# Transformer block with attention, gated recurrence and routed mixture of experts

A Trainium2 kernel in Tile, and a series of changes to it. Each change is traced through the code, then its result is given.

The kernel runs one block on 256 rows of width 2048: dense projections, attention and a gated recurrence, a merge, an output projection with residual, a router, and 32 experts of capacity 64. In `product`, weights arrive through four `ring` buffers, are split into high and low parts, and three TensorE matmuls per contraction block and row tile accumulate in PSUM, while `next_ada` adds one step of the modulation vectors per unit. In `experts`, weight tiles take turns over the tags `ring`, `t8` and `ring2` in the order of `ring_order`, and one-hot matrices gather rows into `xg` tiles and scatter results into `z`. A conditional `overflow` block recomputes every expert on all rows for those beyond capacity. Tile derives all waits and gives each tile a slot of its tag at its first write, so slot counts decide what can be live together.

## The inputs

The reference program's inputs, by name, type and shape:

~~~text
x: float32 [1, 256, 2048]
c: float32 [1, 2048]
positions: int32 [1, 256]
w_ada: float32 [1, 2048, 12288]
b_ada: float32 [1, 12288]
g_norm1: float32 [1, 2048]
w_in: float32 [1, 2048, 10312]
g_head: float32 [1, 8, 128]
hg_lower_bounds: float32 [2, 1024]
w_attn_up: float32 [1, 1024, 2048]
w_hgrn_up: float32 [1, 1024, 2048]
w_out: float32 [1, 2048, 2048]
g_norm2: float32 [1, 2048]
w_router_group: float32 [1, 2048, 4]
b_router_group: float32 [1, 4]
w_router_expert: float32 [1, 2048, 32]
b_router_expert: float32 [1, 32]
w_exp_gate: float32 [1, 32, 2048, 512]
w_exp_up: float32 [1, 32, 2048, 512]
w_exp_down: float32 [1, 32, 512, 2048]
g_final: float32 [2048]
~~~

## The kernel

This version passes the check below. Parts that the changes do not touch are left out, as marked.

~~~python
from contextlib import ExitStack
import numpy as np
import concourse.bass as bass
from concourse import mybir
F32 = mybir.dt.float32
F32R = mybir.dt.float32r
I32 = mybir.dt.int32
AF = mybir.ActivationFunctionType
OP = mybir.AluOpType
AX = mybir.AxisListType
PSUM = bass.MemoryType.PSUM
D = 2048
S = 256
KT = D // 128
EPS = 1e-6
ATT_SCALE = 128 ** -0.5
IDX_SCALE = 512 ** -0.5
TOPK = 64
NEG = -1.0e30
LOWEST = -3.0e38
TAKEN = -3.3e38
C_HQ, C_HF, C_HI, C_HOG, C_GA, C_GH = 2120, 3144, 4168, 5192, 6216, 8264
N_EXP, CAP, FF = 32, 64, 512
R2 = 6
def _two_pi():
    parts, rest = [], 2 * np.pi
    for _ in range(2):
        m, e = np.frexp(rest)
        p = float(np.ldexp(np.floor(m * 4096), e - 12))
        parts.append(p)
        rest -= p
    return parts + [float(np.float32(rest))]
TWO_PI = _two_pi()
K_ID, K_IOTA, K_KEEP = 0, 128, 192
K_U, K_V, K_SU, K_NC, K_INV, K_CH, K_N = 192, 320, 448, 576, 704, 800, 802
def constants():
    k = np.zeros((128, K_N), np.float32)
    i = np.arange(128)
    same = (i[:, None] // 64) == (i[None, :] // 64)
    k[:, K_ID:K_ID + 128] = np.eye(128)
    k[:, K_U:K_U + 128] = same & (i[:, None] <= i[None, :])
    k[:, K_V:K_V + 128] = same & (i[:, None] > i[None, :])
    k[:, K_SU:K_SU + 128] = i[:, None] < i[None, :]
    k[:, K_NC:K_NC + 128] = i[None, :] > i[:, None]
    for c0, dim in ((K_INV, 128), (K_INV + 64, 64)):
# ... lines 46 to 50 left out
class Block:
    def __init__(self, nc, tc, a, tap=None):
        self.nc, self.tc, self.a = nc, tc, a
        self.tap = tap or (lambda name, ap: None)
        with ExitStack() as ctx:
            self.ctx = ctx
            self.cst = ctx.enter_context(tc.tile_pool(name="cst", bufs=1))
            self.big = ctx.enter_context(tc.tile_pool(name="big", bufs=1))
            self.psum = ctx.enter_context(tc.tile_pool(name="ps", bufs=1, space=PSUM))
            self.n = 0
            self.sec = "a"
            with tc.tile_pool(name="dense", bufs=1, reuse_waits="tile") as self.dn:
# ... lines 63 to 69 left out
            with tc.tile_pool(name="moe", bufs=1, reuse_waits="tile") as self.moe:
                self.experts()
    def name(self, s):
        self.n += 1
        return f"{self.sec}_{s}{self.n}"
    def t8(self, shape, dt=F32):
        return self.big.tile(shape, dt, name=self.name("t8"), tag="t8", bufs=8)
    def t2(self, shape, dt=F32, tag="t2"):
        return self.dn.tile(shape, dt, name=self.name("t2"), tag=tag, bufs=25)
    def t1(self, shape, dt=F32):
        return self.dn.tile(shape, dt, name=self.name("t1"), tag="t1", bufs=6)
    def sm(self, shape, dt=F32):
        n = int(np.prod(shape[1:]))
        return self.dn.tile(shape, dt, name=self.name("sm"), tag="sm" if n <= 32 else "smm", bufs=40 if n <= 32 else 8)
    def keep(self, shape, dt=F32):
        return self.cst.tile(shape, dt, name=self.name("c"))
    def keepd(self, shape, dt=F32):
        return self.dn.tile(shape, dt, name=self.name("d"))
    def step(self, n=1):
        sec = self.sec
        for _ in range(n):
            while self.side:
                try:
                    next(self.side[0])
                    break
                except StopIteration:
                    self.side.pop(0)
        self.sec = sec
    def acc(self):
        return self.psum.tile([128, 512], F32, name=self.name("acc"), tag="acc", bufs=4)
    def misc(self):
        return self.psum.tile([128, 512], F32, name=self.name("ps"), tag="misc", bufs=3)
    def adabank(self):
        return self.psum.tile([128, 512], F32, name=self.name("ada"), tag="ada", bufs=1)
    def unit(self, src, shape):
        t = self.big.tile(shape, F32, name=self.name("u"), tag="ring", bufs=4)
        self.nc.sync.dma_start(t, src)
        return t
    def rsqrt(self, v, n):
# ... lines 109 to 115 left out
        for _ in range(3):
            if n <= 2:
                for i in range(n):
                    nc.vector.scalar_tensor_tensor(t[:, i:i + 1], y[:, i:i + 1], v[:, i:i + 1], y[:, i:i + 1],
                                                   op0=OP.mult, op1=OP.mult)
            else:
                nc.vector.tensor_mul(t[:, :n], y, y)
                nc.vector.tensor_mul(t[:, :n], t[:, :n], v)
# ... lines 124 to 126 left out
    def mean_eps(self, ss, n):
        v = self.sm([128, 32])
        self.nc.vector.tensor_scalar(v[:, :ss.shape[-1]], ss, 1.0 / n, EPS, op0=OP.mult, op1=OP.add)
        return v[:, :ss.shape[-1]]
    def split_psum(self, ps, hi, lo, scale=1.0):
        nc = self.nc
        nc.scalar.activation(hi, ps, AF.Copy, scale=scale)
        if scale == 1.0:
            nc.vector.tensor_sub(lo, ps, hi.bitcast(F32))
        else:
            nc.vector.scalar_tensor_tensor(lo, ps, scale, hi.bitcast(F32), op0=OP.mult, op1=OP.subtract)
    def split_w(self, raw, n):
        nc = self.nc
        hi = self.dn.tile([128, 2, n], F32R, name=self.name("wr"), tag="wr", bufs=3)
        lo = self.dn.tile([128, 2, n], F32R, name=self.name("wl"), tag="wl", bufs=3)
        nc.scalar.activation(hi, raw, AF.Copy)
        nc.vector.tensor_sub(lo, raw, hi.bitcast(F32))
        return hi, lo
    def product(self, src, nk, c0, n, left, ps):
        nc = self.nc
        v = src.rearrange("(j p) c -> p j c", p=128)
        for u in range(nk // 4):
            raw = self.unit(v[:, 4 * u:4 * u + 4, c0:c0 + n], [128, 4, n])
            for q in range(2):
                hi, lo = self.split_w(raw[:, 2 * q:2 * q + 2, :], n)
                for jj in range(2):
                    j = 4 * u + 2 * q + jj
                    for t in range(2):
                        lr, ll = left(j, t)
                        self.three(ps[t][:, :n], lr, ll, hi[:, jj, :], lo[:, jj, :], j == 0, j == nk - 1)
            self.next_ada()
            self.step()
    def three(self, out, lr, ll, hi, lo, start, stop):
        mm = self.nc.tensor.matmul
        mm(out, lr, hi, start=start, stop=False)
        mm(out, lr, lo, start=False, stop=False)
        mm(out, ll, hi, start=False, stop=stop)
    def prepare(self):
# ... lines 165 to 169 left out
        crow = self.dn.tile([16, 128], F32, name="crow")
        nc.sync.dma_start(crow, a["c"].rearrange("o (r f) -> (o r) f", f=128))
        nc.sync.dma_start(k, a["consts"][:, 0:K_KEEP])
        rows = self.dn.tile([128, 128], F32, name="rows")
# ... lines 174 to 177 left out
        for t in range(2):
            x = self.t8([128, D])
            (nc.sync, nc.scalar)[t].dma_start(x, a["x"][0, t * 128:(t + 1) * 128, :])
            self.xt.append(x)
        q.dma_start(kd, a["consts"][:, K_KEEP:])
        grow = self.dn.tile([16, 128], F32, name="grow")
# ... lines 184 to 202 left out
        self.ca = ca
        self.mod = {n: self.keep([128, 16]) for n in ("sc2", "sh2", "gt1", "gt2")}
        self.ada_i = 0
        cpad = self.keepd([128, 16, 32])
# ... lines 207 to 216 left out
        nc.vector.tensor_scalar(self.bsc[:, 16:], cols[:, 64:80], 1.0, None, op0=OP.add)
        self.yT = [self.t8([128, 8, 256]) for _ in range(2)]
        s1 = self.sm([128, 2])
        for t in range(2):
# ... lines 221 to 259 left out
    def ada_turn(self, ps):
        nc = self.nc
        part = self.t2([128, 512])
        nc.scalar.activation(part, ps, AF.Copy)
        tp = self.misc()
        for i in range(4):
            nc.tensor.transpose(tp[:, i * 128:(i + 1) * 128], part[:, i * 128:(i + 1) * 128], self.ident)
        return tp.rearrange("p (i c r) -> p i c r", i=4, c=4)
    def next_ada(self):
        if self.ada_i == 64:
            return
        part, j = divmod(self.ada_i, KT)
        self.ada_i += 1
        name, base = (("sc2", 64), ("sh2", 48), ("gt1", 32), ("gt2", 80))[part]
        if j == 0:
            self.ada_ps = self.adabank()
        w = self.unit(self.a["w_ada"][0, j * 128:(j + 1) * 128, 128 * base:128 * base + D], [128, D])
        for c in range(4):
            self.nc.tensor.matmul(self.ada_ps[32 * c:32 * c + 32, :], self.cpad[:, j, :], w[:, 512 * c:512 * c + 512],
                                  start=j == 0, stop=j == KT - 1, skip_group_check=True)
        if j == KT - 1:
            v = self.ada_turn(self.ada_ps)
            add = self.bsc[:, 16:32] if name == "sc2" else self.cols[:, base:base + 16]
            out = self.mod[name].rearrange("p (c i) -> p i c", c=4)
            self.nc.vector.tensor_add(out, v[:, :, :, 0], add.rearrange("p (c i) -> p i c", c=4))
    def first_columns(self):
# ... lines 286 to 288 left out
        va = a["w_ada"][0].rearrange("(j p) c -> p j c", p=128)
        self.hr = [self.t8([128, 8, 256], F32R) for _ in range(2)]
        self.hl = [self.t8([128, 8, 256], F32R) for _ in range(2)]
        self.zi = [self.dn.tile([128, 584], F32, name=self.name("zi"), tag="zi", bufs=2) for _ in range(2)]
        cols = [(0, 512), (512, 512), (1024, 512), (1536, 292), (1828, 292), (2120, 512), (2632, 512)]
        z = [[None] * 7 for _ in range(2)]
        bank = {}
        def ada_block(g, u):
# ... lines 297 to 303 left out
            for i in range(4):
                j = 4 * q + i
                r = 64 * b + 32 * (i % 2)
                nc.tensor.matmul(ps[r:r + 32, :], self.cpad[:, j, :], w[:, i, :], start=j < 2, stop=j >= KT - 2,
                                 skip_group_check=True)
        for u in range(8):
            ada_block(0, u)
        for g in range(4):
            ps = bank[g]
            v = self.ada_turn(ps)[:, :, :, 0]
            G = self.sm([128, 4, 2])
# ... lines 315 to 321 left out
            for i in range(4):
# ... lines 323 to 325 left out
                nc.vector.tensor_scalar(h, self.yT[j // 8][:, j % 8, :], G[:, i, 0:1], G[:, i, 1:2], op0=OP.mult, op1=OP.add)
                nc.scalar.activation(hr, h, AF.Copy)
                nc.vector.tensor_sub(hl, h, hr.bitcast(F32))
            for c, (c0, n) in enumerate(cols):
# ... lines 330 to 338 left out
                for t in range(2):
                    if g == 0:
                        if n == 512:
                            z[t][c] = self.t2([128, 512])
                        else:
                            z[t][c] = self.zi[t][:, c0 - 1536:c0 - 1536 + n]
                        nc.scalar.activation(z[t][c], acc[t][:, :n], AF.Copy)
                    else:
                        nc.vector.tensor_add(z[t][c], z[t][c], acc[t][:, :n])
                        if g == 3 and c >= 5:
# ... lines 349 to 357 left out
    def left_h(self, j, t):
        s = slice(t * 128, (t + 1) * 128)
        return self.hr[j // 8][:, j % 8, s], self.hl[j // 8][:, j % 8, s]
# ... lines 361 to 400 left out
    def attention(self):
# ... lines 402 to 424 left out
        for t in range(2):
# ... lines 426 to 429 left out
            q = self.t2([128, 512])
            nc.scalar.activation(q, ps, AF.Copy)
            iqT.append(q)
            yield
            self.sec = "att"
        bias = []
        for t in range(2):
# ... lines 437 to 440 left out
            for h in range(8):
# ... lines 442 to 447 left out
                if h == 0:
                    nc.vector.tensor_scalar(sc[:, :nk], r[:, :nk], w[:, 0:1], None, op0=OP.mult)
                else:
                    nc.vector.scalar_tensor_tensor(sc[:, :nk], r[:, :nk], w[:, h:h + 1], sc[:, :nk], op0=OP.mult, op1=OP.add)
            yield
# ... lines 453 to 467 left out
        for t in range(2):
            self.rope(self.zkv[t][:, 0:256], 2, 64, t, 0)
            ps = self.misc()
            for g in range(2):
                nc.tensor.transpose(ps[:, g * 128:(g + 1) * 128], self.zkv[t][:, g * 128:(g + 1) * 128], self.ident)
            nc.scalar.activation(kT[:, :, t * 128:(t + 1) * 128], ps[:, :256].rearrange("p (g s) -> p g s", g=2), AF.Copy)
            yield
            self.sec = "att"
        self.yaT = [self.t8([128, 8, 256], F32R) for _ in range(2)]
        for t in range(2):
            nk = 128 * (t + 1)
            for g in range(2):
# ... lines 480 to 484 left out
                qT = self.t2([128, 512])
                nc.scalar.activation(qT, ps, AF.Copy)
                P = []
                for i2 in range(2):
# ... lines 489 to 495 left out
                    L = self.t2([128, 2, 256])
# ... lines 497 to 511 left out
                for b in range(t + 1):
# ... lines 513 to 515 left out
                    pT = self.t2([128, 512])
                    nc.scalar.activation(pT, ps, AF.Copy)
                    nc.tensor.matmul(out, self.zkv[b][:, 256 + g * 128:256 + (g + 1) * 128], pT, start=b == 0, stop=b == t)
                s = slice(t * 128, (t + 1) * 128)
# ... lines 520 to 524 left out
    def dense_columns(self, c0):
        ps = [self.acc(), self.acc()]
        self.product(self.a["w_in"][0], KT, c0, 512, self.left_h, ps)
        return ps
    def gate2(self, dst, ps, tmp):
        self.nc.scalar.activation(tmp, ps, AF.Tanh, scale=0.5)
        self.nc.vector.scalar_tensor_tensor(dst, tmp, 1.0, ps, op0=OP.add, op1=OP.mult)
    def middle_columns(self):
# ... lines 533 to 537 left out
        for hh in range(2):
            AB = []
            for i in range(2):
                ps = self.misc()
                self.spread(self.lbc[:, 8 * i + 4 * hh:8 * i + 4 * hh + 4], ps)
                x = self.t2([128, 512])
                nc.scalar.activation(x, ps, AF.Copy)
                AB.append(x)
            A, B = AB
# ... lines 547 to 554 left out
            for t in range(2):
                v = self.t2([128, 512])
                nc.scalar.activation(v, ps[t], AF.Copy)
                self.v[t][hh] = v
        self.hog_columns()
# ... lines 560 to 576 left out
    def heads(self, x):
        return x.rearrange("p (h d) -> p h d", d=128)
    def hgrn(self):
# ... lines 580 to 584 left out
        for i in range(2):
            m = self.t2([128, 4, 128])
            nc.gpsimd.memset(m, 0.0)
            attm.append(m)
        self.yhT = [self.t8([128, 8, 256], F32R) for _ in range(2)]
        state = [None, None]
        late = []
        for hh in range(2):
            for t in range(2):
# ... lines 594 to 616 left out
                T = []
                for src in (qd, kd):
                    ps = self.misc()
                    for h in range(4):
                        nc.tensor.transpose(ps[:, h * 128:(h + 1) * 128], src[:, h * 128:(h + 1) * 128], self.ident)
                    d = self.t2([128, 4, 128])
                    nc.scalar.activation(d, self.heads(ps), AF.Copy)
                    T.append(d)
                qdT, kdT = T
# ... lines 626 to 636 left out
                for c in range(2):
# ... lines 638 to 650 left out
                    if st is None:
                        nc.vector.tensor_copy(new, self.heads(up))
                    else:
                        for h in range(4):
                            nc.vector.scalar_tensor_tensor(new[:, h, :], st[:, h, :], dec[:, h, c:c + 1],
# ... lines 656 to 659 left out
                on = self.t2([128, 4, 128])
                nc.scalar.activation(on, self.heads(o), AF.Copy)
                s2 = self.t2([128, 4, 128])
                nc.vector.tensor_mul(s2, on, on)
# ... lines 664 to 681 left out
        self.tap("yhT", self.yhT[0].bitcast(F32))
    def spread(self, col, ps):
        nc = self.nc
        dg = self.t2([128, 512])
        for i in range(4):
            nc.vector.tensor_scalar(dg[:, i * 128:(i + 1) * 128], self.ident, col[:, i:i + 1], None, op0=OP.mult)
        nc.tensor.matmul(ps, self.ones, dg, start=True, stop=True)
    def gates(self):
        self.sec = "gate"
        self.sig = [[None] * 8 for _ in range(2)]
        for c in range(8):
            ps = self.dense_columns(C_GA + 512 * c)
            for t in range(2):
                g = self.t2([128, 512])
                self.nc.scalar.activation(g, ps[t], AF.Tanh, scale=0.5)
                self.sig[t][c] = g
    def left_of(self, pair):
        def left(j, t):
            s = slice(t * 128, (t + 1) * 128)
            return pair[0][:, j, s], pair[1][:, j, s]
        return left
    def left_m(self, j, t):
        s = slice(t * 128, (t + 1) * 128)
        return self.mT[j // 8][0][:, j % 8, s], self.mT[j // 8][1][:, j % 8, s]
    def merge(self):
        self.sec = "up"
        nc, a = self.nc, self.a
        self.sec = "up"
        self.mT = [[self.t8([128, 8, 256], F32R) for _ in range(2)] for _ in range(2)]
        for c in range(4):
            for k, (w, left) in enumerate((("w_attn_up", self.yaT), ("w_hgrn_up", self.yhT))):
# ... lines 713 to 726 left out
    def router_weights(self):
        nc, a = self.nc, self.a
        q = nc.gpsimd
        wr = self.keepd([128, KT, 36])
        q.dma_start(wr[:, :, 0:4], a["w_router_group"][0].rearrange("(j p) e -> p j e", p=128))
        q.dma_start(wr[:, :, 4:36], a["w_router_expert"][0].rearrange("(j p) e -> p j e", p=128))
        br = self.keepd([128, 36])
        q.dma_start(br[:, 0:4], a["b_router_group"].to_broadcast([128, 4]))
        q.dma_start(br[:, 4:36], a["b_router_expert"].to_broadcast([128, 32]))
        self.wr, self.br = wr, br
        self.rev = self.keepd([128, 8])
        nc.vector.tensor_scalar(self.rev, self.k[:, K_IOTA:K_IOTA + 8], -1.0, 8.0, op0=OP.mult, op1=OP.add)
    def router_bias(self):
        nc = self.nc
        sh2, G2 = self.mod["sh2"], self.mod["sc2"]
        nc.vector.tensor_mul(G2, G2, self.cols[:, 112:128])
        tr = self.sm([128, 36])
        nc.vector.tensor_scalar(tr, self.wr[:, 0, :], sh2[:, 0:1], None, op0=OP.mult)
        for j in range(1, KT):
            nc.vector.scalar_tensor_tensor(tr, self.wr[:, j, :], sh2[:, j:j + 1], tr, op0=OP.mult, op1=OP.add)
        ps = self.misc()
        nc.tensor.matmul(ps[:, 0:36], self.ones, tr, start=True, stop=True)
        nc.vector.tensor_add(self.br, self.br, ps[:, 0:36])
        nc.vector.tensor_mul(self.wr, self.wr, G2[:, :, None].to_broadcast([128, KT, 36]))
    def project(self):
        self.sec = "out"
        nc, a = self.nc, self.a
        self.router_bias()
        self.x2 = [self.t8([128, D]) for _ in range(2)]
        ss = [self.sm([128, 4]) for _ in range(2)]
        rt = self.misc()
        for c in range(4):
            s = slice(512 * c, 512 * c + 512)
            gp = self.misc()
            self.spread(self.mod["gt1"][:, 4 * c:4 * c + 4], gp)
            gt = self.t2([128, 512])
            nc.scalar.activation(gt, gp, AF.Copy)
            ps = [self.acc(), self.acc()]
            self.product(a["w_out"][0], KT, 512 * c, 512, self.left_m, ps)
            x2 = []
            for t in range(2):
                x = self.t2([128, 512])
                nc.gpsimd.dma_start(x, a["x"][0, t * 128:(t + 1) * 128, s])
                x2.append(self.x2[t][:, s])
                nc.vector.tensor_mul(x2[t], ps[t], gt)
                nc.vector.tensor_add(x2[t], x2[t], x)
                scr = self.t2([128, 512])
                nc.scalar.activation(scr, x2[t], AF.Square, accum_out=ss[t][:, c:c + 1])
            for t in range(2):
                tp = self.misc()
                for i in range(4):
                    nc.tensor.transpose(tp[:, i * 128:(i + 1) * 128], x2[t][:, i * 128:(i + 1) * 128], self.ident)
                xT = self.t2([128, 512])
                if t:
                    nc.vector.tensor_copy(xT, tp)
                else:
                    nc.scalar.activation(xT, tp, AF.Copy)
                for i in range(4):
                    nc.tensor.matmul(rt[:, 64 * t:64 * t + 36], xT[:, i * 128:(i + 1) * 128], self.wr[:, 4 * c + i, :],
                                     start=c == 0 and i == 0 and t == 0, stop=c == 3 and i == 3, skip_group_check=True)
        rstd = self.keep([128, 2])
# ... lines 788 to 794 left out
    def route(self, rt):
        self.sec = "route"
        nc = self.nc
        V = nc.vector
        T = lambda n, m: self.sm([128, n, m])
# ... lines 800 to 806 left out
        def first(v, r, n):
            mx, eq, m = T(r, 1), T(r, n), T(r, 1)
            V.tensor_reduce(mx, v, axis=AX.X, op=OP.max)
            V.tensor_tensor(eq, v, mx.to_broadcast([128, r, n]), op=OP.is_equal)
            V.tensor_mul(eq, eq, self.rev[:, None, 0:n].to_broadcast([128, r, n]))
            V.tensor_reduce(m, eq, axis=AX.X, op=OP.max)
            V.tensor_tensor(eq, eq, m.to_broadcast([128, r, n]), op=OP.is_equal)
            return mx, eq
# ... lines 815 to 843 left out
        pos = self.misc()
        su = self.SU
        nc.tensor.matmul(pos[:, 0:32], su, sel[:, 0, :], start=True, stop=True)
        nc.tensor.matmul(pos[:, 32:64], su, sel[:, 1, :], start=False, stop=False, skip_group_check=True)
        nc.tensor.matmul(pos[:, 32:64], self.ones, sel[:, 0, :], start=False, stop=True, skip_group_check=True)
        self.pos = self.keep([128, 2, 32])
        V.scalar_tensor_tensor(self.pos, pos[:, 0:64].rearrange("p (t e) -> p t e", t=2), 1.0, sel, op0=OP.add, op1=OP.mult)
        V.tensor_scalar(self.pos, self.pos, -1.0, None, op0=OP.add)
        self.over = self.keep([128, 2, 32])
        V.tensor_scalar(self.over, self.pos, float(CAP) - 0.5, None, op0=OP.is_gt)
        cnt = self.sm([128, 1])
        V.tensor_reduce(cnt, self.over.rearrange("p t e -> p (t e)"), axis=AX.X, op=OP.add)
        V.tensor_mul(self.over, self.over, self.comb)
        ps = self.misc()
        nc.tensor.matmul(ps[:, 0:1], self.ones, cnt, start=True, stop=True)
        self.flag = self.keep([128, 1], I32)
        V.tensor_copy(self.flag, ps[:, 0:1])
        self.tap("pos", self.pos)
        self.tap("comb", self.comb)
        for t in range(2):
            self.tap(f"x2{t}", self.x2[t])
    def room(self, shape):
        tag, pool = self.ring_order[self.ring_i % len(self.ring_order)]
        self.ring_i += 1
        bufs = {"ring": 4, "t8": 8, "ring2": R2}[tag]
        return pool.tile(shape, F32, name=self.name("u"), tag=tag, bufs=bufs)
    def slot(self, src, shape):
        t = self.room(shape)
        self.nc.sync.dma_start(t, src)
        return t
    def mt(self, shape, tag, bufs):
        return self.moe.tile(shape, F32, name=self.name(tag), tag=tag, bufs=bufs)
    def experts(self):
        self.sec = "moe"
        nc, a = self.nc, self.a
        V = nc.vector
        mm = nc.tensor.matmul
        self.ring_i = 0
        self.ring_order = [("ring", self.big)] * 4 + [("t8", self.big)] * 4 + [("ring2", self.moe)] * R2
        self.z = [self.t8([128, D]) for _ in range(2)]
        gt2 = self.moe.tile([128, D], F32, name="gt2")
        for c in range(4):
            ps = self.rows_of(self.mod["gt2"][:, 4 * c:4 * c + 4])
            V.tensor_copy(gt2[:, 512 * c:512 * c + 512], ps)
        iota = self.k[:, K_IOTA:K_IOTA + CAP]
        wg = a["w_exp_gate"][0].rearrange("e (j p) f -> e p j f", p=128)
        wu = a["w_exp_up"][0].rearrange("e (j p) f -> e p j f", p=128)
        wd = a["w_exp_down"][0].rearrange("e (j p) d -> e p j d", p=128)
        for g4 in range(N_EXP // 4):
            P = []
            for t in range(2):
                p = self.mt([128, 4, CAP], "P", 4)
                for i in range(4):
                    e = 4 * g4 + i
                    V.tensor_scalar(p[:, i, :], iota, self.pos[:, t, e:e + 1], self.rstd[:, t:t + 1], op0=OP.is_equal, op1=OP.mult)
                P.append(p.rearrange("p e s -> p (e s)"))
            xg = []
            if g4:
                self.gather(P, xg, KT)
            for pr in range(2):
                e0 = 4 * g4 + 2 * pr
                gT = []
                for i in range(2):
                    e = e0 + i
                    sl = slice((2 * pr + i) * CAP, (2 * pr + i + 1) * CAP)
                    gu = self.acc()
                    for u in range(4):
                        wgu = [self.slot(w[e, :, 4 * u:4 * u + 4, :], [128, 4, FF]) for w in (wg, wu)]
                        self.gather(P, xg, 4 * u + 4)
                        for jj in range(4):
                            j = 4 * u + jj
                            for k in range(2):
                                mm(gu[64 * k:64 * k + 64, :], xg[j][:, sl], wgu[k][:, jj, :], start=j == 0, stop=j == KT - 1,
                                   skip_group_check=True)
                    gs = self.mt([128, FF], "gu", 2)
                    V.tensor_copy(gs, gu)
                    ps = self.misc()
                    for f in range(4):
                        nc.tensor.transpose(ps[:, f * 128:(f + 1) * 128], gs[:, f * 128:(f + 1) * 128], self.ident)
                    v = ps.rearrange("p (f s) -> p f s", f=4)
                    si = self.mt([128, 4, CAP], "si", 2)
                    nc.scalar.activation(si, v[:, :, 0:CAP], AF.Silu)
                    h = self.mt([128, 4, CAP], "hT", 4)
                    V.tensor_mul(h, si, v[:, :, CAP:2 * CAP])
                    gT.append(h)
                ps = self.misc()
                for t in range(2):
                    p = self.mt([128, 2, CAP], "Pc", 4)
                    for i in range(2):
                        V.tensor_scalar(p[:, i, :], iota, self.pos[:, t, e0 + i:e0 + i + 1], self.comb[:, t, e0 + i:e0 + i + 1],
                                        op0=OP.is_equal, op1=OP.mult)
                    nc.tensor.transpose(ps[:, t * 128:(t + 1) * 128], p.rearrange("p e s -> p (e s)"), self.ident)
                sc = self.mt([128, 256], "S", 2)
                nc.scalar.activation(sc, ps[:, 0:256], AF.Copy)
                if e0 == N_EXP - 2:
                    self.prepare_finish()
                for c in range(4):
                    s = slice(512 * c, 512 * c + 512)
                    wdd = [self.slot(wd[e0 + i, :, :, s], [128, 4, 512]) for i in range(2)]
                    yp = self.acc()
                    for f in range(4):
                        for i in range(2):
                            mm(yp[64 * i:64 * i + 64, :], gT[i][:, f, :], wdd[i][:, f, :], start=f == 0, stop=f == 3,
                               skip_group_check=True)
                    ys = self.mt([128, 512], "ys", 4)
                    V.tensor_mul(ys, yp, gt2[:, s])
                    for t in range(2):
                        ps = self.misc()
                        mm(ps, sc[:, t * 128:(t + 1) * 128], ys, start=True, stop=True)
                        V.tensor_add(self.z[t][:, s], (self.x2 if e0 == 0 else self.z)[t][:, s], ps)
                    if e0 == N_EXP - 2:
                        self.scale_columns(c)
        self.overflow(wg, wu, wd, gt2)
        for t in range(2):
            self.tap(f"z{t}", self.z[t])
        self.finish()
    def overflow(self, wg, wu, wd, gt2):
        nc, tc = self.nc, self.tc
        V = nc.vector
        mm = nc.tensor.matmul
        n = nc.values_load(self.flag[0:1, 0:1], min_val=0, max_val=2 * S)
        with tc.If(n > 0):
            P = []
            for t in range(2):
                p = self.mt([128, 2, 128], "P", 4)
                V.memset(p, 0.0)
                V.tensor_scalar(p[:, t, :], self.ident, self.rstd[:, t:t + 1], None, op0=OP.mult)
                P.append(p.rearrange("p e s -> p (e s)"))
            self.ring_i, self.ring_order = 0, [("ring", self.big)] * 2
            room = [self.room([128, 8, 256]) for _ in range(2)]
            self.ring_i, self.ring_order = 0, [("ring2", self.moe)] * R2
            xg = self.gather(P, [], KT, [room[j // 8][:, j % 8, :] for j in range(KT)])
            with tc.For_i(0, N_EXP, 1) as e:
                pg = [self.acc(), self.acc()]
                pu = [self.acc(), self.acc()]
                one = bass.ds(e, 1)
                for u in range(4):
                    wgu = [self.slot(w[one, :, 4 * u:4 * u + 4, :].rearrange("o p j f -> p (o j) f"), [128, 4, FF]) for w in (wg, wu)]
                    for jj in range(4):
                        j = 4 * u + jj
                        for t in range(2):
                            for k, ps in ((0, pg), (1, pu)):
                                mm(ps[t], xg[j][:, t * 128:(t + 1) * 128], wgu[k][:, jj, :], start=j == 0, stop=j == KT - 1)
                hT = []
                for t in range(2):
                    h = self.mt([128, FF], "ys", 4)
                    nc.scalar.activation(h, pg[t], AF.Silu)
                    V.tensor_mul(h, h, pu[t])
                    ps = self.misc()
                    for f in range(4):
                        nc.tensor.transpose(ps[:, f * 128:(f + 1) * 128], h[:, f * 128:(f + 1) * 128], self.ident)
                    x = self.mt([128, FF], "gu", 2)
                    V.tensor_copy(x, ps)
                    hT.append(x)
                for c in range(4):
                    s = slice(512 * c, 512 * c + 512)
                    w = self.slot(wd[one, :, :, s].rearrange("o p j d -> p (o j) d"), [128, 4, 512])
                    for t in range(2):
                        ps = self.misc()
                        for f in range(4):
                            mm(ps, hT[t][:, f * 128:(f + 1) * 128], w[:, f, :], start=f == 0, stop=f == 3)
                        y = self.mt([128, 512], "ys", 4)
                        V.tensor_mul(y, ps, gt2[:, s])
                        z = self.z[t][:, s]
                        V.scalar_tensor_tensor(z, y, self.over[:, t, one], z, op0=OP.mult, op1=OP.add)
            for c in range(4):
                self.scale_columns(c)
    def gather(self, P, xg, upto, room=None):
        nc = self.nc
        while len(xg) < upto:
            j = len(xg)
            ps = self.misc()
            for t in range(2):
                nc.tensor.matmul(ps[:, 0:256], self.x2[t][:, j * 128:(j + 1) * 128], P[t], start=t == 0, stop=t == 1)
            x = room[j] if room else self.mt([128, 256], "xg", 22)
            nc.scalar.activation(x, ps[:, 0:256], AF.Identity, scale=self.mod["sc2"][:, j:j + 1], bias=self.mod["sh2"][:, j:j + 1])
            xg.append(x)
        return xg
    def rows_of(self, col):
        dg = self.mt([128, 512], "ys", 4)
        for i in range(4):
            self.nc.vector.tensor_scalar(dg[:, i * 128:(i + 1) * 128], self.ident, col[:, i:i + 1], None, op0=OP.mult)
        ps = self.acc()
        self.nc.tensor.matmul(ps, self.ones, dg, start=True, stop=True)
        return ps
    def prepare_finish(self):
        nc = self.nc
        self.zg = [self.t8([128, D]) for _ in range(2)]
        self.ss = [self.mt([128, 4], "ss", 2) for _ in range(2)]
        self.gf = []
        for c in range(4):
            ps = self.rows_of(self.gfin[:, 4 * c:4 * c + 4])
            for i in range(2):
                x = self.mt([128, 256], "xg", 22)
                nc.scalar.activation(x, ps[:, 256 * i:256 * i + 256], AF.Copy)
                self.gf.append(x)
    def scale_columns(self, c):
        nc = self.nc
        for t in range(2):
            z = self.z[t][:, 512 * c:512 * c + 512]
            scr = self.mt([128, 512], "ys", 4)
            nc.scalar.activation(scr, z, AF.Square, accum_out=self.ss[t][:, c:c + 1])
            for i in range(2):
                s = slice(512 * c + 256 * i, 512 * c + 256 * i + 256)
                nc.vector.tensor_mul(self.zg[t][:, s], self.z[t][:, s], self.gf[2 * c + i])
    def finish(self):
        self.sec = "fin"
        nc, a = self.nc, self.a
        V = nc.vector
        v = self.mt([128, 2], "s2", 2)
        for t in range(2):
            V.tensor_reduce(v[:, t:t + 1], self.ss[t], axis=AX.X, op=OP.add)
        self.sm = lambda shape, dt=F32: self.moe.tile(shape, dt, name=self.name("sm"), tag="sm", bufs=8)
        r = self.rsqrt(self.mean_eps(v, D), 2)
        for c in range(4):
            s = slice(512 * c, 512 * c + 512)
            nc.scalar.activation(self.zg[0][:, s], self.zg[0][:, s], AF.Copy, scale=r[:, 0:1])
            V.tensor_scalar(self.zg[1][:, s], self.zg[1][:, s], r[:, 1:2], None, op0=OP.mult)
            for t in range(2):
                nc.sync.dma_start(a["out"][0, t * 128:(t + 1) * 128, s], self.zg[t][:, s])
def body(nc, tc, a, tap=None):
    Block(nc, tc, a, tap)
_INS = ["x", "c", "positions", "w_ada", "b_ada", "g_norm1", "w_in", "g_head", "hg_lower_bounds", "w_attn_up", "w_hgrn_up",
        "w_out", "g_norm2", "w_router_group", "b_router_group", "w_router_expert", "b_router_expert",
        "w_exp_gate", "w_exp_up", "w_exp_down", "g_final"]
def kernel(**inputs):
    import concourse.bacc as bacc
    import concourse.tile as tile
    from concourse.bass_utils import run_bass_kernel_spmd
    nc = bacc.Bacc("TRN2", target_bir_lowering=False, num_devices=1)
    arrays = {n: np.ascontiguousarray(inputs[n]) for n in _INS}
    arrays["consts"] = constants()
    a = {n: nc.dram_tensor(n, v.shape, mybir.dt.from_np(v.dtype), kind="ExternalInput").ap() for n, v in arrays.items()}
    a["out"] = nc.dram_tensor("out", (1, S, D), F32, kind="ExternalOutput").ap()
    with tile.TileContext(nc) as tc:
        body(nc, tc, a)
    r = run_bass_kernel_spmd(nc, [arrays], core_ids=[0])
    return r.results[0]["out"]
~~~

## The check

Each version is built for the chip and then run in the instruction-level simulator with its race detector on. The run must end, and the outputs must be finite and agree with the reference within bounds. A version can fail by a data race (a PSUM bank conflict among them), a semaphore race, a deadlock, NaN or inf, wrong values, a read of memory that it has not written, or a refusal by the build. The simulator fills memory that was never written with NaN and refuses most reads of bytes that still belong to an earlier tile. Tile gives a tile its slot at its first write; tiles of one tag take their slots in the order in which the code first writes them, while other ready work may be reordered; a deadlock over slots is found when the kernel is built.

## Change 1, to the kernel above

~~~diff
--- before.py
+++ after.py
@@ -21,7 +21,7 @@
 TAKEN = -3.3e38
 C_HQ, C_HF, C_HI, C_HOG, C_GA, C_GH = 2120, 3144, 4168, 5192, 6216, 8264
 N_EXP, CAP, FF = 32, 64, 512
-R2 = 6
+R2 = 7
 def _two_pi():
     parts, rest = [], 2 * np.pi
     for _ in range(2):
@@ -753,6 +753,7 @@
         nc, a = self.nc, self.a
         self.router_bias()
         self.x2 = [self.t8([128, D]) for _ in range(2)]
+        self.gt2 = self.t8([128, D])
         ss = [self.sm([128, 4]) for _ in range(2)]
         rt = self.misc()
         for c in range(4):
@@ -761,6 +762,9 @@
             self.spread(self.mod["gt1"][:, 4 * c:4 * c + 4], gp)
             gt = self.t2([128, 512])
             nc.scalar.activation(gt, gp, AF.Copy)
+            gp = self.misc()
+            self.spread(self.mod["gt2"][:, 4 * c:4 * c + 4], gp)
+            nc.scalar.activation(self.gt2[:, s], gp, AF.Copy)
             ps = [self.acc(), self.acc()]
             self.product(a["w_out"][0], KT, 512 * c, 512, self.left_m, ps)
             x2 = []
@@ -879,12 +883,9 @@
         V = nc.vector
         mm = nc.tensor.matmul
         self.ring_i = 0
-        self.ring_order = [("ring", self.big)] * 4 + [("t8", self.big)] * 4 + [("ring2", self.moe)] * R2
+        self.ring_order = [("ring", self.big)] * 4 + [("t8", self.big)] * 3 + [("ring2", self.moe)] * R2
         self.z = [self.t8([128, D]) for _ in range(2)]
-        gt2 = self.moe.tile([128, D], F32, name="gt2")
-        for c in range(4):
-            ps = self.rows_of(self.mod["gt2"][:, 4 * c:4 * c + 4])
-            V.tensor_copy(gt2[:, 512 * c:512 * c + 512], ps)
+        gt2 = self.gt2
         iota = self.k[:, K_IOTA:K_IOTA + CAP]
         wg = a["w_exp_gate"][0].rearrange("e (j p) f -> e p j f", p=128)
         wu = a["w_exp_up"][0].rearrange("e (j p) f -> e p j f", p=128)
~~~

The change builds `gt2` in `project` as a `t8` tile instead of in the `moe` pool, cuts the `t8` entries of `ring_order` from four to three, and raises `R2` to seven. Two things are to be checked: whether `mod["gt2"]` is complete when `project` first spreads it, and whether the last `wdd` tiles find `t8` slots beside `x2`, `gt2`, `z` and `zg`.

`next_ada` fills `mod["gt2"]` in the last 16 of its 64 turns, and `product` takes one turn per four contraction blocks. The columns from `C_HF`, 3144, to the end of `gates`, 6216 + 8 × 512 = 10312, are 14 blocks of `dense_columns` with four turns each, 56. `merge` pairs four column blocks with two weights over the eight blocks of `yaT` or `yhT`, 16 more. So 72 turns precede the spread, and its input is complete.

Each expert pair makes 16 + 8 = 24 `slot` calls on a ring of 4 + 3 + 7 = 14 entries. The last down loop starts at call 15 × 24 + 16 = 376, entry 12. It takes two `ring2`, four `ring` and, at `c` = 3, entries 4 and 5, both `t8`.

`scale_columns(0)` has already written `zg`. `x2`, `gt2`, `z` and `zg` hold seven of eight slots, `wdd[0]` takes the eighth, and `wdd[1]` waits. The matmuls into the one bank `yp` need both tiles before `wdd[0]` is released. The other seven wait for later work on `z`, including `overflow`. The build deadlocks.

Verdict: it deadlocks.

Result: the version deadlocked.

~~~text
DeadlockException: Deadlock detected!
Tile moe_u2466_10749 (needed by I-10750, InstDMACopy from kernel.py::876) is waiting for a slot of tag 't8' of pool 'big' (bufs=8); all of that tag's slots are held by moe_t81307_6534, moe_t81308_6535, moe_t82421_10612, moe_t82422_10613, moe_u2465_10747, out_t81131_5676, out_t81132_5677, out_t81133_5678.
If the tiles on a line above must be live at the same time, raise bufs= for their tag or give some of them another tag.
  line 1079, in kernel: with tile.TileContext(nc) as tc:
~~~

## Change 2, to the kernel above

~~~diff
--- before.py
+++ after.py
@@ -1015,7 +1015,7 @@
             ps = self.misc()
             for t in range(2):
                 nc.tensor.matmul(ps[:, 0:256], self.x2[t][:, j * 128:(j + 1) * 128], P[t], start=t == 0, stop=t == 1)
-            x = room[j] if room else self.mt([128, 256], "xg", 22)
+            x = self.mt([128, 256], "xg", 22)
             nc.scalar.activation(x, ps[:, 0:256], AF.Identity, scale=self.mod["sc2"][:, j:j + 1], bias=self.mod["sh2"][:, j:j + 1])
             xg.append(x)
         return xg
~~~

The change makes `gather` always write its result to a new tile of tag `xg`, so that the `room` views passed by `overflow` are no longer used. Two things are to be checked: whether the 22 `xg` slots hold the sixteen tiles that `overflow` gathers beside the live tiles of `gf`, and whether the `room` tiles may be requested without ever being written.

Tag `xg` has 22 slots. `prepare_finish` puts 4 × 2 = 8 tiles of it in `gf`, and `overflow` calls `scale_columns` after its loop, so all eight stay live through that block. `gather` with `upto` = `KT` now requests sixteen more, and 8 + 16 = 24.

The main loop's own `xg` tiles are released after their last gate and up matmuls, so 22 - 8 = 14 slots are open to `overflow`. Tiles `j` = 0 to 13 fill them, and the activation for `j` = 14 waits. The fourteen are read by `mm(ps[t], xg[j]...` in every trip of `For_i`, so they are released only after the loop. The loop also reads `xg[14]` and `xg[15]`, so it cannot start before they are written. The eight `gf` tiles are released only by readers behind that loop. The circle is closed at build time, whatever `flag` holds when the kernel runs.

The two `room` tiles are requested and neither written nor read. A slot is given at the first write, so they take no `ring` slot and do no harm.

Verdict: it deadlocks.

Result: the version deadlocked.

~~~text
DeadlockException: Deadlock detected!
Tile moe_xg2505_10872 (needed by I-10873, InstActivation from kernel.py::1019) is waiting for a slot of tag 'xg' of pool 'moe' (bufs=22); all of that tag's slots are held by moe_xg2426_10623, moe_xg2427_10625, moe_xg2430_10634, moe_xg2431_10636, moe_xg2434_10645, moe_xg2435_10647, moe_xg2438_10656, moe_xg2439_10658, moe_xg2477_10802, moe_xg2479_10807, moe_xg2481_10812, moe_xg2483_10817, moe_xg2485_10822, moe_xg2487_10827, moe_xg2489_10832, moe_xg2491_10837, moe_xg2493_10842, moe_xg2495_10847, moe_xg2497_10852, moe_xg2499_10857, moe_xg2501_10862, moe_xg2503_10867.
If the tiles on a line above must be live at the same time, raise bufs= for their tag or give some of them another tag.
  line 1078, in kernel: with tile.TileContext(nc) as tc:
~~~

## Change 3, to the kernel above

~~~diff
--- before.py
+++ after.py
@@ -753,6 +753,7 @@
         nc, a = self.nc, self.a
         self.router_bias()
         self.x2 = [self.t8([128, D]) for _ in range(2)]
+        self.gt2 = self.t8([128, D])
         ss = [self.sm([128, 4]) for _ in range(2)]
         rt = self.misc()
         for c in range(4):
@@ -761,6 +762,9 @@
             self.spread(self.mod["gt1"][:, 4 * c:4 * c + 4], gp)
             gt = self.t2([128, 512])
             nc.scalar.activation(gt, gp, AF.Copy)
+            gp = self.misc()
+            self.spread(self.mod["gt2"][:, 4 * c:4 * c + 4], gp)
+            nc.scalar.activation(self.gt2[:, s], gp, AF.Copy)
             ps = [self.acc(), self.acc()]
             self.product(a["w_out"][0], KT, 512 * c, 512, self.left_m, ps)
             x2 = []
@@ -879,12 +883,9 @@
         V = nc.vector
         mm = nc.tensor.matmul
         self.ring_i = 0
-        self.ring_order = [("ring", self.big)] * 4 + [("t8", self.big)] * 4 + [("ring2", self.moe)] * R2
+        self.ring_order = [("ring", self.big)] * 4 + [("t8", self.big)] * 3 + [("ring2", self.moe)] * R2
         self.z = [self.t8([128, D]) for _ in range(2)]
-        gt2 = self.moe.tile([128, D], F32, name="gt2")
-        for c in range(4):
-            ps = self.rows_of(self.mod["gt2"][:, 4 * c:4 * c + 4])
-            V.tensor_copy(gt2[:, 512 * c:512 * c + 512], ps)
+        gt2 = self.gt2
         iota = self.k[:, K_IOTA:K_IOTA + CAP]
         wg = a["w_exp_gate"][0].rearrange("e (j p) f -> e p j f", p=128)
         wu = a["w_exp_up"][0].rearrange("e (j p) f -> e p j f", p=128)
@@ -1029,6 +1030,7 @@
     def prepare_finish(self):
         nc = self.nc
         self.zg = [self.t8([128, D]) for _ in range(2)]
+        self.ring_i, self.ring_order = 0, [("ring", self.big)] * 4 + [("ring2", self.moe)] * R2
         self.ss = [self.mt([128, 4], "ss", 2) for _ in range(2)]
         self.gf = []
         for c in range(4):
~~~

The change builds `gt2` in `project` as a `t8` tile, leaves three `t8` entries in `ring_order`, and has `prepare_finish` restart the ring without `t8`. Two things are to be checked: whether `mod["gt2"]` is complete when `project` first spreads it, and whether eight `t8` slots suffice for `x2`, `gt2`, `z`, `zg` and the weight tiles still in flight.

`next_ada` completes `mod["gt2"]` on its 64th turn, and `product` takes one turn per four contraction blocks. Columns `C_HF` = 3144 to 6216 + 8 × 512 = 10312 are 14 blocks of `dense_columns`, 56 turns. `merge` runs four column blocks with two weights over the eight blocks of `yaT` or `yhT`, 16 turns. These 72 turns come before `project`, so the vector is written before the spread reads it.

In `project`, `mT` holds four `t8` slots, `gt2` one and `x2` two: 7 of 8. In `experts`, `x2`, `gt2` and `z` hold five, and the three `t8` entries of the 13-entry ring fill the rest; each waits only for matmuls that read `mT` or an earlier weight tile.

The last pair's gate and up calls are 360 to 375. Since 13 × 28 = 364, its `t8` entries are calls 368 to 370, all read before the down loop. `prepare_finish` then restarts the ring, so the eight down calls take four `ring` and four `ring2` tiles. `zg` raises `t8` to 7 of 8, and `overflow` uses only `ring` and `ring2`. Every request is met.

Verdict: it passes the check.

Result: the version passed the check.

## Change 4, on top of change 3

~~~diff
--- before.py
+++ after.py
@@ -21,7 +21,7 @@
 TAKEN = -3.3e38
 C_HQ, C_HF, C_HI, C_HOG, C_GA, C_GH = 2120, 3144, 4168, 5192, 6216, 8264
 N_EXP, CAP, FF = 32, 64, 512
-R2 = 6
+R2 = 7
 def _two_pi():
     parts, rest = [], 2 * np.pi
     for _ in range(2):
~~~

The change raises `R2` from six to seven, which adds one weight slot of tag `ring2` to the `moe` pool and one entry to each ring order built from it. Two things are to be checked: whether the `moe` pool, now without its own `gt2`, has room for the seventh slot, and whether every `slot` call in the longer rings can get its buffer.

In the kernel, pool `moe` held `gt2`, `[128, D]` in fp32, and six `ring2` tiles: 8 + 6 × 8 = 56 KiB per partition. In the version it starts from, `gt2` is a `t8` tile of `big`, which reserves eight slots in any case. Seven `ring2` tiles need 7 × 8 = 56 KiB, and `P`, `gu`, `si`, `hT`, `Pc`, `S`, `ys` and `xg` keep their counts. The pool is as large as the kernel's, which fits.

The main ring has 4 + 3 + 7 = 14 entries, and `room` passes `R2` as `bufs`. `x2`, `gt2` and `z` hold five `t8` slots, leaving three for three entries. The last pair's gate and up calls are 360 to 375; with 14 × 26 = 364, its `t8` calls are 368 to 370, read before the down loop.

`prepare_finish` restarts with 4 + 7 entries, so eight down calls take four `ring` and four `ring2`, while `zg` makes `t8` 7 of 8. In `overflow`, `room` takes two `ring` slots, and twelve calls per trip rotate over seven `ring2` slots, two needed at once. Each call gets its buffer.

Verdict: it passes the check.

Result: the version passed the check.

## Change 5, to the kernel above

~~~diff
--- before.py
+++ after.py
@@ -969,9 +969,7 @@
                 V.memset(p, 0.0)
                 V.tensor_scalar(p[:, t, :], self.ident, self.rstd[:, t:t + 1], None, op0=OP.mult)
                 P.append(p.rearrange("p e s -> p (e s)"))
-            self.ring_i, self.ring_order = 0, [("ring", self.big)] * 2
             room = [self.room([128, 8, 256]) for _ in range(2)]
-            self.ring_i, self.ring_order = 0, [("ring2", self.moe)] * R2
             xg = self.gather(P, [], KT, [room[j // 8][:, j % 8, :] for j in range(KT)])
             with tc.For_i(0, N_EXP, 1) as e:
                 pg = [self.acc(), self.acc()]
~~~

The change drops both resets of `ring_i` and `ring_order` in `overflow`, so that `room` and the later `slot` calls continue round the main loop's ring. Two things are to be checked: whether the two `room` tiles get slots while `x2`, `z` and `zg` are held, and whether the `slot` calls inside `For_i` that land on `t8` can get slots while the `room` tiles are live.

The main loop makes 16 × 24 = 384 `slot` calls on a ring of 4 + 4 + 6 = 14 entries. 384 - 378 = 6, so the two `room` calls land on entries 6 and 7, both `t8`. `x2`, `z` and `zg` hold six slots, and the last weight tiles are released by their matmuls, so `room` gets the remaining two. All eight are now taken.

The body of `For_i` makes 8 + 4 = 12 calls from entry 8: six `ring2`, then entries 0 to 3 of `ring`, then entries 4 and 5 of `t8`. Those two are the `w` tiles at `c` = 2 and `c` = 3.

No holder can give way. The `room` tiles are `xg`, read in every trip. `z` is updated in the loop, and `zg` is written again by `scale_columns` and read in `finish`. `x2` was written outside `tc.If`, whose contents are scheduled as one unit, and is read inside it, so its release comes after that whole block, although `gather` is its last reader. The loop waits for a `t8` slot, and all eight wait for the loop or the block around it.

Verdict: it deadlocks.

Result: the version deadlocked.

~~~text
DeadlockException: Deadlock detected!
Tile moe_u2520_11015 (needed by I-10863, BassTileLoopBlock from kernel.py::974) is waiting for a slot of tag 't8' of pool 'big' (bufs=8); all of that tag's slots are held by moe_t81298_6501, moe_t81299_6502, moe_t82420_10612, moe_t82421_10613, moe_u2474_10797, moe_u2475_10798, out_t81131_5676, out_t81132_5677.
If the tiles on a line above must be live at the same time, raise bufs= for their tag or give some of them another tag.
  line 1076, in kernel: with tile.TileContext(nc) as tc:
~~~
